# A change to a kernel

A Trainium2 kernel in Tile. Each change is traced through the code before it is run; then its result is given, and at the end why.

## The inputs

From the reference program:

~~~python
D_MODEL = 1024
BATCH = 1
SEQ = 512
DEPTH = 1
D_MIX = D_MODEL
ATT_HEADS = 8
ATT_KV_HEADS = 2
ATT_HEAD_DIM = 64
WINDOW = 128
ATT_BLOCK = 128
GLA_HEADS = 4
GLA_DK = 64
GLA_DV = 128
GLA_GATE_RANK = 16
GLA_TAU = 16.0
GLA_CHUNK = 64
PEER_HEADS = 8
PEER_QDIM = 256
N_KEYS = 128
N_EXPERTS = N_KEYS * N_KEYS
PEER_TOPK = 16
PEER_BLOCK = 128
NORM_EPS = 1e-6
ATT_Q_W = ATT_HEADS * ATT_HEAD_DIM
ATT_KV_W = ATT_KV_HEADS * ATT_HEAD_DIM
GLA_QK_W = GLA_HEADS * GLA_DK
GLA_V_W = GLA_HEADS * GLA_DV
IN_SIZES = (ATT_Q_W, ATT_KV_W, ATT_KV_W, GLA_QK_W, GLA_QK_W, GLA_V_W, GLA_V_W, GLA_GATE_RANK)
IN_WIDTH = sum(IN_SIZES)
CHUNK = 64
Q_BLOCK = 128
EPS = 1e-6
D_FF = 2816
N_MOD = 9
MLA_HEADS = 8
MLA_Q_RANK = 768
MLA_KV_RANK = 256
MLA_NOPE = 128
MLA_ROPE = 64
MLA_V = 128
ROPE_THETA = 10000.0
GDN_HEADS = 8
GDN_DK = 128
GDN_DV = 128
CONV_W = 4
N_BRANCH = 2
D_IN = sum(IN_SPLITS)
_drawn_inputs = setup_inputs
def setup_inputs(seed=0):
    out = dict(first_inputs(seed))
    for name, value in second_inputs(seed + 1).items():
        if name != "x":
            out[name + "_2"] = value
    return out
def setup_inputs(seed=0):
    import zlib
    import numpy as np
    out = dict(_drawn_inputs(seed))
    spreads = {}
    factors = {'b_ada': 3.802,
     'norm1_w': 8.0,
     'attn_sinks': 64.0,
     'gla_gate_bias': 8.0,
     'gla_norm_w': 8.0,
     'norm2_w': 8.0,
     'peer_wq': 3.906,
     'peer_subkeys': 3.896,
     'peer_u': 4.333,
     'peer_v': 3.869,
     'final_norm_w': 2.813,
     'b_ada_2': 7.28,
     'g_ffn1_2': 7.25,
     'g_mix_2': 6.02,
     'g_q_lat_2': 8.0,
     'w_uq_2': 3.418,
     'g_kv_lat_2': 8.0,
     'g_gdn_out_2': 8.0,
     'g_ffn2_2': 7.564}
    for name, (base, spread) in spreads.items():
        noise = np.random.default_rng([zlib.crc32(name.encode()), seed]).standard_normal(out[name].shape)
        drawn = base * np.exp(spread * noise) if base else spread * noise
        out[name] = __import__('jax').numpy.asarray(drawn.astype(out[name].dtype))
    for name, factor in factors.items():
        out[name] = (out[name] * factor).astype(out[name].dtype)
    return out
~~~

## The kernel

This version passes the check below. Parts that the changes do not touch are left out, as marked.

~~~python
# ... lines 1 to 5 stand in the diff
from concourse import mybir
F32 = mybir.dt.float32
F32R = mybir.dt.float32r
F16 = mybir.dt.float16
U32 = mybir.dt.uint32
I32 = mybir.dt.int32
AF = mybir.ActivationFunctionType
OP = mybir.AluOpType
AX = mybir.AxisListType
S = 512
D = 1024
NT = 4
TD = 384
NTG = TD // 32
NF = 64
EPS = 1e-6
# ... lines 22 to 26 left out
for _n, _w in (("b_ada", 48), ("norm1", 8), ("norm2", 8), ("final", 8), ("b_ada2", 72), ("g_ffn1", 8),
               ("g_mix", 8), ("g_q", 6), ("g_kv", 2), ("g_ffn2", 8), ("g_final", 8), ("gla_norm", 1),
               ("gla_bias", 2), ("g_gdn", 1), ("conv", 96), ("dt_bias", 1), ("a_log", 1), ("sinks", 8)):
# ... lines 30 to 63 left out
class Kern:
    def __init__(self, tc, ctx, I, out, stop=None):
        self.tc, self.nc, self.ctx, self.I, self.out, self.stop = tc, tc.nc, ctx, I, out, stop
        E = ctx.enter_context
        self.cp = E(tc.tile_pool(name="cp", bufs=1))
        self.wp = E(tc.tile_pool(name="wp", bufs=1))
        self.ps = E(tc.tile_pool(name="ps", bufs=2, space=bass.MemoryType.PSUM))
        self.dp = E(tc.tile_pool(name="dp", bufs=1, space=bass.MemoryType.DRAM))
        cp = self.cp
        self.xT = cp.tile([128, 8, S], F32, name="xT")
        self.hhi = cp.tile([128, 8, S], F32R, name="hhi")
        self.hlo = cp.tile([128, 8, S], F32R, name="hlo")
# ... lines 76 to 78 left out
        self.mod1 = cp.tile([128, 48], F32, name="mod1")
        self.mod2 = cp.tile([128, 72], F32, name="mod2")
        self.modc = cp.tile([128, 64], F32, name="modc")
    def bank(self, tag, bufs=2):
        return self.ps.tile([128, 512], F32, name="ps_" + tag, tag=tag, bufs=bufs)
    def v(self, name, i=None):
        o, w = VEC[name]
        return self.vec[:, o:o + w] if i is None else self.vec[:, o + i:o + i + 1]
    def cload(self, pool, name):
        o, w = COFF[name]
        t = pool.tile([128, w], F32, name="c_" + name)
        self.nc.sync.dma_start(t, self.I["cst"][:, o:o + w])
        return t
    def split(self, hi, lo, src):
        self.nc.scalar.copy(hi, src)
        self.nc.vector.tensor_sub(lo, src, hi.bitcast(F32))
    @contextmanager
    def ring(self, bufs):
        old = getattr(self, "wr", None)
        with self.tc.tile_pool(name="wr", bufs=bufs) as self.wr:
            yield
        self.wr = old
    def wload(self, src, cols=1024):
        nc = self.nc
        raw = self.wp.tile([128, 1024], F32, name="wraw", bufs=3)
        nc.sync.dma_start(raw[:, :cols], src)
        hi = self.wr.tile([128, 1024], F32R, name="whi")
        lo = self.wr.tile([128, 1024], F32R, name="wlo")
        self.split(hi[:, :cols], lo[:, :cols], raw[:, :cols])
        return hi, lo
    def mm3(self, ps, w, c0, xhi, xlo, start, stop):
        nc = self.nc
        hi, lo = w[0][:, c0:c0 + 128], w[1][:, c0:c0 + 128]
        nc.tensor.matmul(ps, hi, xhi, start=start, stop=False)
        nc.tensor.matmul(ps, hi, xlo, start=False, stop=False)
        nc.tensor.matmul(ps, lo, xhi, start=False, stop=stop)
    def proj(self, src, hi, lo, kt=8, tag="mm"):
        w = self.wload(src.rearrange("p k m -> p (k m)"), kt * 128)
        ps = self.bank(tag)
        n = hi.shape[2]
        for k in range(kt):
            self.mm3(ps[:, :n], w, k * 128, hi[:, k, :], lo[:, k, :], k == 0, k == kt - 1)
        return ps
# ... lines 122 to 133 left out
    def colsum(self, pst, c0, sq, n_step=1):
        for n in range(NT):
            c = c0 + n * n_step
            self.nc.tensor.matmul(pst[:, c:c + 1], sq[:, n * 128:(n + 1) * 128], self.ones[:, :1],
                                  start=True, stop=True)
    def rowbc(self, ps, cols):
        for n in range(NT):
            self.nc.tensor.transpose(ps[:, n * 128:(n + 1) * 128], cols[:, n:n + 1].to_broadcast([128, 128]),
                                     self.ident)
    def rstd_row(self, pool, tiles, dim, eps=EPS):
        nc = self.nc
        acc = None
        for i, x in enumerate(tiles):
            sq = pool.tile([128, S], F32, name="n_sq", bufs=2)
            nc.scalar.activation(sq, x, AF.Square)
            if acc is None:
                acc = pool.tile([128, S], F32, name="n_acc", bufs=1)
                first = sq
            elif i == 1:
                nc.vector.tensor_add(acc, first, sq)
            else:
                nc.vector.tensor_add(acc, acc, sq)
        pst = self.bank("c")
        self.colsum(pst, 0, acc)
        ss = pool.tile([128, 4], F32, name="n_ss", bufs=2)
        nc.vector.tensor_scalar(ss, pst[:, :4], 1.0 / dim, eps, op0=OP.mult, op1=OP.add)
        r = pool.tile([128, 4], F32, name="n_r", bufs=2)
        self.rsqrt(pool, r, ss, 4)
        ps = self.bank("c")
        self.rowbc(ps, r)
        return ps
    def norm_mod(self, x, hi, lo, A, B):
        nc, n = self.nc, x.shape[1]
# ... lines 167 to 180 stand in the diff
        src = self.I[name]
# ... lines 182 to 197 stand in the diff
        return r
    def resid(self, m, ps, gate):
        self.nc.vector.scalar_tensor_tensor(self.xT[:, m, :], ps, gate, self.xT[:, m, :], op0=OP.mult, op1=OP.add)
    def run(self):
        nc, tc, I = self.nc, self.tc, self.I
        nc.sync.dma_start(self.vec, I["vec"])
        o, w = COFF["ident"]
        nc.sync.dma_start(self.ident, I["cst"][:, o:o + w])
        nc.vector.memset(self.ones, 1.0)
        with tc.tile_pool(name="ada1", bufs=1) as pa:
# ... lines 208 to 220 stand in the diff
        self.norm_mod(self.xT, self.hhi, self.hlo, A, self.mod1[:, 24:32])
        self.peer()
        if self.done("peer"):
            return
        with tc.tile_pool(name="fn1", bufs=1) as p:
            R = self.rstd_row(p, [self.xT[:, k, :] for k in range(8)], D)
            for k in range(8):
                nc.vector.scalar_tensor_tensor(self.xT[:, k, :], self.xT[:, k, :], self.v("final", k), R,
                                               op0=OP.mult, op1=OP.mult)
        self.second()
    def done(self, name):
        if self.stop != name:
# ... lines 233 to 263 stand in the diff
            nc.tensor.transpose(pv[:, n * 128:(n + 1) * 128], avT[:, n * 128:(n + 1) * 128], self.ident)
        nc.scalar.copy(vt, pv.rearrange("p (n d) -> p n d", n=NT))
        for n in range(NT):
            nk = 256 if n else 128
            k0 = (n - 1) * 128 if n else 0
# ... lines 269 to 272 left out
            for g in range(2):
                gs = slice(g * 64, g * 64 + 64)
                for j2 in range(2):
                    pS = self.bank("a" if g == 0 else "b")
                    for jj in range(2):
                        j = 2 * j2 + jj
                        o = pS[:, jj * 256:jj * 256 + nk]
                        nc.tensor.matmul(o, aqT[gs, j, n * 128:(n + 1) * 128], akT[gs, k0:k0 + nk],
                                         start=True, stop=True)
                        h = 4 * g + j
                        nc.vector.tensor_tensor_reduce(P[:, h, :nk], o, mk, 1.0, self.v("sinks", h),
                                                       OP.add, OP.max, mx[:, h:h + 1])
            ng = q.tile([128, 8], F32, name="att_ng", bufs=2)
            nc.vector.tensor_scalar(ng, mx, -1.0, None, op0=OP.mult)
            es = q.tile([128, 8], F32, name="att_es", bufs=2)
            nc.vector.tensor_add(es, self.v("sinks"), ng)
            nc.scalar.activation(es, es, AF.Exp)
            sm = q.tile([128, 8], F32, name="att_sm", bufs=2)
            for h in range(8):
                nc.scalar.activation(P[:, h, :nk], P[:, h, :nk], AF.Exp, bias=ng[:, h:h + 1],
                                     accum_out=sm[:, h:h + 1])
            nc.vector.tensor_add(sm, sm, es)
            rc = q.tile([128, 8], F32, name="att_rc", bufs=2)
# ... lines 296 to 301 stand in the diff
                for kb in range(nb):
                    pT = self.bank("a" if g == 0 else "b")
                    for j in range(4):
                        nc.tensor.transpose(pT[:, j * 128:(j + 1) * 128],
                                            P[:, 4 * g + j, kb * 128:(kb + 1) * 128], self.ident)
                    PT = q.tile([128, 512], F32, name="attPT", bufs=3)
                    nc.scalar.copy(PT, pT)
                    nc.tensor.matmul(pO[gs, :], vt[:, (n - nb + 1 + kb), gs], PT,
                                     start=(kb == 0), stop=(kb == nb - 1))
            o3 = pO.rearrange("p (j t) -> p j t", j=4)
# ... lines 312 to 336 stand in the diff
        for i in range(2):
            nc.scalar.copy(kT[:, i, :], self.proj(I["w_in"][7 + i], self.hhi, self.hlo))
        for i in range(2):
            nc.scalar.mul(qT[:, i, :], self.proj(I["w_in"][9 + i], self.hhi, self.hlo), 0.125)
        vt = q.tile([128, 4, NT, 128], F32, name="g_vt")
        for h in range(4):
            gv = q.tile([128, S], F32, name="g_gv", bufs=2)
            nc.scalar.copy(gv, self.proj(I["w_in"][11 + h], self.hhi, self.hlo))
# ... lines 345 to 347 left out
            nc.scalar.copy(vt[:, h], pv.rearrange("p (n d) -> p n d", n=NT))
# ... lines 349 to 352 left out
        att = {}
        for i in range(2):
            go = q.tile([128, 2, S], F32, name="g_go")
            nc.scalar.activation(eb[:, i, :], b[:, i, :], AF.Exp, scale=T)
            nc.vector.tensor_mul(qE[:, i, :], qT[:, i, :], eb[:, i, :])
            for hh in range(2):
                att[hh] = q.tile([128, NT, 128], F32, name=f"g_att{hh}")
                nc.gpsimd.memset(att[hh], 0.0)
            for li in range(7):
                if li < 6:
                    L = GLA_LEVELS[li]
                    d = q.tile([128, S], F32, name="g_d", bufs=2)
# ... lines 365 to 367 left out
                    ref = bv[:, :, 0, L - 1:L].to_broadcast([128, nb, L])
                    nc.vector.tensor_sub(dv[:, :, 0, :], ref, bv[:, :, 0, :])
                    nc.vector.tensor_sub(dv[:, :, 1, :], bv[:, :, 1, :], ref)
                    nc.scalar.activation(d, d, AF.Exp, scale=T)
                    kl = q.tile([128, S], F32, name="g_kl", bufs=2)
                    ql = q.tile([128, S], F32, name="g_ql", bufs=2)
                    nc.gpsimd.tensor_mul(kl, kT[:, i, :], d)
                    nc.vector.tensor_mul(ql, qT[:, i, :], d)
                else:
                    kl, ql = kT[:, i, :], qT[:, i, :]
# ... lines 378 to 386 stand in the diff
            bv = b[:, i, :].rearrange("p (n l) -> p n l", l=64)
            nc.vector.tensor_sub(d.rearrange("p (n l) -> p n l", l=64), bv[:, :, 63:64].to_broadcast([128, 8, 64]), bv)
            nc.scalar.activation(d, d, AF.Exp, scale=T)
            nc.vector.tensor_mul(d, kT[:, i, :], d)
            pk = self.bank("c")
            for n in range(NT):
                nc.tensor.transpose(pk[:, n * 128:(n + 1) * 128], d[:, n * 128:(n + 1) * 128], self.ident)
            kt = q.tile([128, NT, 128], F32, name="g_kt", bufs=1)
            nc.scalar.copy(kt, pk.rearrange("p (n d) -> p n d", n=NT))
            pU = [self.bank("a"), self.bank("b")]
            for n in range(NT):
                for e in range(2):
                    es = slice(e * 64, e * 64 + 64)
                    for hh in range(2):
                        nc.tensor.matmul(pU[e][hh * 64:hh * 64 + 64, n * 128:(n + 1) * 128],
                                         kt[es, n, hh * 64:hh * 64 + 64], vt[es, 2 * i + hh, n, :],
                                         start=True, stop=True)
            St = q.tile([128, 8, 128], F32, name="g_S", bufs=1)
            for c in range(1, 8):
# ... lines 406 to 409 left out
                else:
                    nc.vector.scalar_tensor_tensor(St[:, c, :], St[:, c - 1, :],
                                                   eb[:, i, (c - 1) * 64 + 63:(c - 1) * 64 + 64], U,
                                                   op0=OP.mult, op1=OP.add)
            for hh in range(2):
                h = 2 * i + hh
                hs = slice(hh * 64, hh * 64 + 64)
                po = self.bank("c")
                for n in range(NT):
                    ts = slice(n * 128, (n + 1) * 128)
                    nc.tensor.matmul(po[:, ts], vt[:, h, n, :], att[hh][:, n, :], start=True, stop=False)
                    for e in range(2):
                        c = 2 * n + e
                        if c:
                            cs = slice(c * 64, c * 64 + 64)
                            nc.tensor.matmul(po[:, cs], St[hs, c, :], qE[hs, i, cs], start=False, stop=(e == 1))
# ... lines 426 to 432 stand in the diff
            nc.vector.tensor_scalar(ss, pst[:, :8], 1.0 / 128, EPS, op0=OP.mult, op1=OP.add)
            r = q.tile([128, 8], F32, name="g_r")
            self.rsqrt(q, r, ss, 8)
            for hh in range(2):
                h = 2 * i + hh
# ... lines 438 to 444 stand in the diff
                nc.vector.tensor_mul(t, t, go[:, hh, :])
                self.split(mhi[:, 4 + h, :], mlo[:, 4 + h, :], t)
    def peer(self):
        nc, tc, I = self.nc, self.tc, self.I
        self.act_d = self.dp.tile([NF // 4, 128, 4 * TD], F32, name="act_d")
        self.G_d = self.dp.tile([NTG, 128, 128 * 32], F32, name="G_d")
        with ExitStack() as st:
            gp = st.enter_context(tc.tile_pool(name="pga", bufs=1))
            self.idx = [gp.tile([128, 128], I32, name=f"gidx{i}") for i in range(2)]
            self.gate0 = gp.tile([128, 128], F32, name="gate0")
            self.htok = gp.tile([128, D], F32, name="htok")
            self.gacc = gp.tile([128, D], F32, name="gacc")
            ga = self.gather_steps(gp)
            with self.ring(4), tc.tile_pool(name="pe", bufs=1) as p:
                tabs = [p.tile([128, TD, 2], F16, name=f"tab{i}") for i in range(4)]
                u = self.peer_u(p)
                with tc.tile_pool(name="pt", bufs=1) as q:
                    self.peer_topk(q, tabs, u)
                with tc.tile_pool(name="pg", bufs=1) as q:
                    self.peer_gates(q, tabs, u, ga)
                for _ in u:
                    next(ga, None)
            with self.ring(7), tc.tile_pool(name="pv", bufs=1) as p:
                self.peer_v(p, ga)
            self.gather_out(gp)
    def hidden(self, i2, out):
        ps = self.proj(self.I["peer_u"][i2], self.hhi[:, :, 128:], self.hlo[:, :, 128:])
        self.nc.scalar.activation(out, ps[:, :TD], AF.Gelu)
# ... lines 473 to 485 left out
    def gather_steps(self, gp):
        nc, keep = self.nc, self.tc.keep_in_program_order
        hid = gp.tile([128, 128], F32, name="hid0")
        for k in range(128):
            g = self.gather(gp, self.I["peer_u_rows"], 0, k)
            junk = gp.tile([128, D], F16, name="gjunk", bufs=1)
            keep(nc.vector.scalar_tensor_tensor(junk, g, 1.0, self.htok, op0=OP.mult, op1=OP.mult,
                                                accum_out=hid[:, k:k + 1]))
# ... lines 494 to 496 left out
        src = self.I["peer_v"].rearrange("a b d -> (a b) d")
# ... lines 498 to 525 left out
    def peer_topk(self, q, tabs, u):
        nc, I = self.nc, self.I
# ... lines 528 to 540 left out
        for hp in range(16):
            qT = q.tile([128, S], F32, name="pqT", bufs=2)
            nc.scalar.copy(qT, self.proj(I["peer_wq"][hp], self.hhi, self.hlo))
            pz = self.bank("a")
# ... lines 545 to 564 left out
            half = q.tile([128, 2, 8, 16], U32, name="half", bufs=2)
# ... lines 566 to 640 left out
    def peer_v(self, p, ga):
        nc, I = self.nc, self.I
        acc = [self.bank(t) for t in "abc" for _ in range(2)]
# ... lines 644 to 649 left out
        def value(e, act, G):
# ... lines 651 to 654 left out
            hi = p.tile([128, TD], F32R, name="vhi", bufs=3)
            lo = p.tile([128, TD], F32R, name="vlo", bufs=3)
# ... lines 657 to 659 left out
            for t in range(3):
                for d in range(2):
                    ts, ds = slice(t * 128, t * 128 + 128), slice(d * 512, d * 512 + 512)
# ... lines 663 to 668 left out
        while stored or direct:
            if stored:
# ... lines 671 to 676 left out
                next(ga, None)
                n += 1
                if n % 4 == 0:
                    next(ga, None)
            if direct:
# ... lines 682 to 686 left out
                next(ga, None)
                value(e, da, dG)
                next(ga, None)
                if n % 3 == 0:
                    next(ga, None)
        for _ in ga:
            pass
        for t in range(3):
            for d in range(2):
                o = p.tile([128, 512], F32, name="vo", bufs=2)
                nc.scalar.copy(o, acc[2 * t + d])
                pt = self.bank("mm")
                for j in range(4):
                    nc.tensor.transpose(pt[:, j * 128:(j + 1) * 128], o[:, j * 128:(j + 1) * 128], self.ident)
                for j in range(4):
                    m = 4 * d + j
                    x = self.xT[:, m, (t + 1) * 128:(t + 2) * 128]
                    nc.vector.scalar_tensor_tensor(x, pt[:, j * 128:(j + 1) * 128], self.mod1[:, 40 + m:41 + m], x,
                                                   op0=OP.mult, op1=OP.add)
# ... lines 706 to 721 stand in the diff
        self.norm_mod(self.xT, self.hhi, self.hlo, A, m2[:, 24:32])
        self.mix2(half[:, 8:16])
        if self.done("mix2"):
            return
        A = self.amul(32, self.v("g_ffn2"), m2[:, 56:64])
        self.norm_mod(self.xT, self.hhi, self.hlo, A, m2[:, 48:56])
        self.ffn("w2", half[:, 16:24])
        with tc.tile_pool(name="fn2", bufs=1) as p:
            R = self.rstd_row(p, [self.xT[:, k, :] for k in range(8)], D)
            for k in range(8):
                o = p.tile([128, S], F32, name="fo", bufs=3)
                nc.vector.scalar_tensor_tensor(o, self.xT[:, k, :], self.v("g_final", k), R,
                                               op0=OP.mult, op1=OP.mult)
                nc.sync.dma_start(self.out[:, k, :], o)
    def ffn(self, name, gate):
        nc, tc, I = self.nc, self.tc, self.I
        with self.ring(6), tc.tile_pool(name="ff", bufs=1) as p:
            for c0, cn in ((0, 8), (8, 8), (16, 6)):
                H = []
                for f in range(c0, c0 + cn):
                    pg = self.proj(I[name + "_gate"][f], self.hhi, self.hlo)
                    sg = p.tile([128, S], F32, name="f_sg", bufs=2)
                    nc.scalar.activation(sg, pg, AF.Silu)
                    pu = self.proj(I[name + "_up"][f], self.hhi, self.hlo)
                    nc.vector.tensor_mul(sg, sg, pu)
                    hi = p.tile([128, S], F32R, name="f_hi", bufs=11)
# ... lines 748 to 753 stand in the diff
                    for k in range(cn):
                        self.mm3(ps, w, k * 128, H[k][0], H[k][1], k == 0, k == cn - 1)
                    self.resid(m, ps, gate[:, m:m + 1])
    def mix2(self, gate):
        nc, tc, I = self.nc, self.tc, self.I
        with ExitStack() as st:
            st.enter_context(self.ring(4))
            p = st.enter_context(tc.tile_pool(name="m2", bufs=1))
            ohi = p.tile([128, 8, S], F32R, name="ohi")
# ... lines 763 to 773 stand in the diff
                yhi = q.tile([128, 8, S], F32R, name="yhi")
# ... lines 775 to 781 stand in the diff
                    self.resid(m, ps, gate[:, m:m + 1])
    def gated(self, q, wo, wg, ohi, olo):
        nc = self.nc
        pg = self.proj(wg, self.hhi, self.hlo)
        t = q.tile([128, S], F32, name="gt_t", bufs=2)
        nc.scalar.activation(t, pg, AF.Tanh, scale=0.5)
        py = self.proj(wo, ohi, olo)
        nc.vector.scalar_tensor_tensor(t, t, 1.0, py, op0=OP.add, op1=OP.mult)
        return t
    def mla(self, q, ohi, olo):
        nc, tc, I = self.nc, self.tc, self.I
# ... lines 793 to 796 left out
        cos = self.cload(q, "cos")
        sin = self.cload(q, "sin")
        swap = self.cload(q, "swap")
        with tc.tile_pool(name="mlq", bufs=1) as r:
            lat = r.tile([128, 8, S], F32, name="lat")
            for k in range(8):
                nc.scalar.copy(lat[:, k, :], self.proj(I["w_in2"][k], self.hhi, self.hlo))
            self.norm_mod(lat[:, 0:6, :], qhi, qlo, self.v("g_q"), None)
            self.norm_mod(lat[:, 6:8, :], khi, klo, self.v("g_kv"), None)
        with tc.tile_pool(name="mlh", bufs=1) as r:
            self.mla_heads(r, qhi, qlo, khi, klo, cos, sin, swap, ohi, olo)
    def mla_heads(self, q, qhi, qlo, khi, klo, cos, sin, swap, ohi, olo):
        nc, I = self.nc, self.I
        def rope(ps, out):
# ... lines 811 to 820 left out
        scale = 192.0 ** -0.5
        wkv = None
        for h in range(8):
# ... lines 824 to 831 left out
            for z, dst in enumerate((kn, vT)):
                ps = self.bank("mm")
# ... lines 834 to 841 left out
            hs = slice((h % 2) * 64, (h % 2) * 64 + 64)
            pO = self.bank("c")
            for n in range(NT):
                nk = (n + 1) * 128
                ts = slice(n * 128, (n + 1) * 128)
# ... lines 847 to 850 left out
                st = q.tile([128, 4], F32, name="ml_st", bufs=3)
# ... lines 852 to 854 left out
                nc.scalar.activation(P[:, :nk], pS[:, :nk], AF.Exp, bias=st[:, 1:2], scale=scale,
                                     accum_out=st[:, 2:3])
# ... lines 857 to 867 left out
    def gdn(self, q, ohi, olo):
        nc, tc, I = self.nc, self.tc, self.I
# ... lines 870 to 874 left out
        with tc.tile_pool(name="gr", bufs=1) as r:
            reset = self.cload(r, "reset")
            R = r.tile([128, S], F32, name="d_R")
# ... lines 878 to 892 left out
            nc.vector.tensor_tensor_scan(R[0:8], reset[0:8], z, 0.0, OP.mult, OP.add)
            c8 = lambda t: t.rearrange("p (c l) -> p c l", l=64)
            nc.vector.tensor_sub(c8(R[64:72]), c8(R[0:8])[:, :, 63:64].to_broadcast([8, 8, 64]), c8(R[0:8]))
            pt = self.bank("c")
            for n in range(NT):
                nc.tensor.transpose(pt[:, n * 128:(n + 1) * 128], R[:, n * 128:(n + 1) * 128], self.ident)
            nc.scalar.copy(TM, v4(pt))
        cf = q.tile([128, 3, NT, 8], F32, name="d_cf")
        nc.scalar.activation(cf[:, 0], TM[:, :, 0:8], AF.Exp)
        nc.vector.tensor_mul(cf[:, 0], cf[:, 0], TM[:, :, 32:40])
        nc.scalar.activation(cf[:, 1], TM[:, :, 64:72], AF.Exp)
# ... lines 904 to 906 left out
        with tc.tile_pool(name="gdh", bufs=1) as r:
            self.gdn_heads(r, TM, cf, gh, causT, m1T, wm, ohi, olo)
    def gdn_heads(self, q, TM, cf, gh, causT, m1T, wm, ohi, olo):
        nc, I = self.nc, self.I
        T = lambda name, bufs=1: q.tile([128, S], F32, name=name, bufs=bufs)
        v4 = lambda t: t.rearrange("p (n k) -> p n k", n=NT)
        def silu2(dst, src):
            t = T("d_t", 2)
            nc.scalar.activation(t, src, AF.Tanh, scale=0.5)
            nc.vector.scalar_tensor_tensor(dst, t, 1.0, src, op0=OP.add, op1=OP.mult)
        for h in range(8):
            col = lambda z: cf[:, z, :, h:h + 1].to_broadcast([128, NT, 128])
            qkv = []
            for z in range(3):
# ... lines 921 to 927 stand in the diff
                    nc.vector.scalar_tensor_tensor(acc, raw[:, j:j + S], w(j), acc, op0=OP.mult, op1=OP.add)
# ... lines 929 to 935 stand in the diff
                sq = T("d_t", 2)
                nc.scalar.activation(sq, x, AF.Square)
                self.colsum(pst, 4 * z, sq)
            ss = q.tile([128, 8], F32, name="d_ss", bufs=2)
            nc.vector.tensor_scalar(ss, pst[:, :8], 0.25, EPS, op0=OP.mult, op1=OP.add)
# ... lines 941 to 944 left out
            for z, x in enumerate((q2, k2)):
                R = self.bank("c")
                self.rowbc(R, r[:, 4 * z:4 * z + 4])
                nc.vector.tensor_mul(x, x, R)
            pd = self.bank("a")
            self.rowbc(pd, TM[:, :, h])
            LT = T("d_LT", 1)
            nc.vector.tensor_tensor(v4(LT), v4(pd), TM[:, :, h:h + 1].to_broadcast([128, NT, 128]), op=OP.subtract)
            nc.vector.tensor_tensor(v4(LT), v4(LT), causT[:, None, :].to_broadcast([128, NT, 128]), op=OP.add)
# ... lines 954 to 960 stand in the diff
            for n in range(NT):
                ts = slice(n * 128, (n + 1) * 128)
                nc.tensor.matmul(pk[:, ts], k2[:, ts], k2[:, ts], start=True, stop=True)
                nc.tensor.matmul(pq[:, ts], k2[:, ts], q2[:, ts], start=True, stop=True)
            aT = T("d_aT", 2)
            nc.vector.tensor_mul(aT, LT, pq)
# ... lines 967 to 973 stand in the diff
                ts = slice(n * 128, (n + 1) * 128)
                nc.tensor.transpose(pkt[:, ts], k2[:, ts], self.ident)
            kb = T("d_kb", 1)
            kd = T("d_kd", 2)
            nc.vector.tensor_tensor(v4(kb), v4(pkt), col(0), op=OP.mult)
            nc.vector.tensor_tensor(v4(kd), v4(pkt), col(1), op=OP.mult)
            pvt = self.bank("b")
            for n in range(NT):
                ts = slice(n * 128, (n + 1) * 128)
# ... lines 983 to 989 stand in the diff
            px = self.bank("a")
# ... lines 991 to 1004 stand in the diff
                last = s == GDN_LEVELS[-1]
                for n in range(NT):
                    ts = slice(n * 128, (n + 1) * 128)
                    if not last:
                        nc.tensor.matmul(p1[:, ts], XT[:, ts], W[:, ts], start=True, stop=True)
                    nc.tensor.matmul(p2[:, ts], W[:, ts], XT[:, ts], start=True, stop=True)
                if not last:
                    nc.vector.tensor_sub(X, X, p1)
                nc.vector.tensor_sub(XT, XT, p2)
            pw = self.bank("a")
            pu = self.bank("b")
            for n in range(NT):
                ts = slice(n * 128, (n + 1) * 128)
                nc.tensor.matmul(pw[:, ts], kb[:, ts], XT[:, ts], start=True, stop=True)
                nc.tensor.matmul(pu[:, ts], XT[:, ts], vb[:, ts], start=True, stop=True)
            wT = T("d_wT", 2)
            nc.scalar.copy(wT, pw)
# ... lines 1022 to 1028 stand in the diff
                es = slice(e * 64, e * 64 + 64)
                cs = slice(c * 64, c * 64 + 64)
                ts = slice(n * 128, (n + 1) * 128)
                if c:
                    pv = self.bank("a")
                    nc.tensor.matmul(pv[es, 0:128], wT[:, cs], St, start=True, stop=True)
                    nc.vector.tensor_sub(vn[es, ts], u[es, ts], pv[es, 0:128])
                    nc.tensor.matmul(po[:, cs], St, qd[:, cs], start=True, stop=False)
                else:
                    nc.vector.tensor_copy(vn[es, ts], u[es, ts])
                nc.tensor.matmul(po[:, cs], vn[es, ts], aT[es, n * 128 + e * 64:n * 128 + e * 64 + 64],
                                 start=(c == 0), stop=True)
                if c < 7:
                    pn = self.bank("b")
                    nc.tensor.matmul(pn[:, 0:128], kd[es, ts], vn[es, ts], start=True, stop=True)
                    S2 = q.tile([128, 128], F32, name="d_S", bufs=3)
                    if c:
                        nc.vector.scalar_tensor_tensor(S2, St, ed[:, c * 64 + 63:c * 64 + 64], pn[:, 0:128],
                                                       op0=OP.mult, op1=OP.add)
# ... lines 1048 to 1050 left out
            o = T("d_o", 1)
            nc.scalar.copy(o, po)
            sq = T("d_t", 2)
            nc.scalar.activation(sq, o, AF.Square)
            pst = self.bank("c")
            self.colsum(pst, 0, sq)
# ... lines 1057 to 1060 left out
            R = self.bank("c")
# ... lines 1062 to 1070 left out
def prepare(**inp):
# ... lines 1072 to 1102 left out
    W = a["w_in"][0]
    o = np.cumsum([0, 512, 128, 128, 256, 256, 512, 512, 16])
    aq = W[:, :512].reshape(D, 2, 4, 64).transpose(0, 2, 1, 3).reshape(D, 512)
    gl = np.concatenate([W[:, o[7]:o[8]], np.zeros((D, 112), np.float32)], 1)
    W = np.concatenate([W[:, o[1]:o[2]], W[:, o[2]:o[3]], aq, gl, W[:, o[4]:o[5]], W[:, o[3]:o[4]],
                        W[:, o[5]:o[6]], W[:, o[6]:o[7]]], 1)
    d["w_in"] = _tiles(W)
    d["gate_up"] = np.ascontiguousarray(a["gla_gate_up"][0])
    W = a["w_out"][0]
# ... lines 1112 to 1124 left out
    W = a["w_in_2"][0]
# ... lines 1126 to 1131 left out
    W = a["w_uq_2"][0].reshape(768, 8, 192)
    d["w_uq"] = _tiles(np.concatenate([W[:, :, :128].reshape(768, 1024), W[:, :, 128:].reshape(768, 512)], 1))
    W = _tiles(a["w_ukv_2"][0])
# ... lines 1135 to 1139 left out
def build(nc, arrays, out_shape=(128, 8, S), stop=None):
    I = {k: nc.dram_tensor("in_" + k, v.shape, mybir.dt.from_np(v.dtype), kind="ExternalInput").ap()
# ... lines 1142 to 1154 left out
~~~

## The check

Each version is built for the chip and then run in the instruction-level simulator with its race detector on. The run must end, and the outputs must be finite and agree with the reference within bounds. A version can fail by a data race, a semaphore race, a deadlock, NaN or inf, wrong values, a read of memory that it has not written, or a refusal by the build. The simulator fills memory that was never written with NaN and refuses most reads of bytes that still belong to an earlier tile. Tile gives a tile its slot at its first write; tiles of one tag take their slots in the order in which the code first writes them, while other ready work may be reordered; a deadlock over slots is found when the kernel is built.

## Change 1, to the kernel above

~~~diff
--- before.py
+++ after.py
@@ -1,5 +1,6 @@
 import math
 from contextlib import ExitStack, contextmanager
+from itertools import chain
 import numpy as np
 import concourse.bass as bass
 import concourse.tile as tile
@@ -167,14 +168,17 @@
         with self.tc.tile_pool(name="nm", bufs=2) as p:
             R = self.rstd_row(p, [x[:, k, :] for k in range(n)], 128 * n)
             for k in range(n):
-                t = p.tile([128, S], F32, name="n_t", bufs=2)
-                nc.vector.scalar_tensor_tensor(t, x[:, k, :], A[:, k:k + 1], R, op0=OP.mult, op1=OP.mult)
-                if B is None:
-                    self.split(hi[:, k, :], lo[:, k, :], t)
-                else:
-                    nc.scalar.activation(hi[:, k, :], t, AF.Identity, bias=B[:, k:k + 1])
-                    nc.vector.scalar_tensor_tensor(lo[:, k, :], t, B[:, k:k + 1], hi[:, k, :].bitcast(F32),
-                                                   op0=OP.add, op1=OP.subtract)
+                self.mod_tile(p, x[:, k, :], hi[:, k, :], lo[:, k, :], A[:, k:k + 1],
+                              None if B is None else B[:, k:k + 1], R)
+    def mod_tile(self, p, x, hi, lo, a, b, R):
+        nc = self.nc
+        t = p.tile([128, S], F32, name="n_t", bufs=2)
+        nc.vector.scalar_tensor_tensor(t, x, a, R, op0=OP.mult, op1=OP.mult)
+        if b is None:
+            self.split(hi, lo, t)
+        else:
+            nc.scalar.activation(hi, t, AF.Identity, bias=b)
+            nc.vector.scalar_tensor_tensor(lo, t, b, hi.bitcast(F32), op0=OP.add, op1=OP.subtract)
     def ada_setup(self, pool, name):
         nc = self.nc
         c = pool.tile([128, D], F32, name="cb_" + name)
@@ -182,16 +186,18 @@
         nc.sync.dma_start(c, bass.AP(tensor=src.tensor, offset=src.offset, ap=[[0, 128], [1, D]]))
         nc.scalar.activation(c, c, AF.Silu)
         return c
-    def ada(self, pool, cs, src, bias, dst, tiles):
+    def ada_tile(self, pool, cs, src, bias, dst, m):
         nc = self.nc
+        raw = self.wp.tile([128, 1024], F32, name="wraw", bufs=3)
+        nc.sync.dma_start(raw, src[m])
+        junk = pool.tile([128, D], F16, name="ada_junk", bufs=1)
+        d = dst[:, m:m + 1]
+        nc.vector.scalar_tensor_tensor(junk, raw, 1.0, cs, op0=OP.mult, op1=OP.mult, accum_out=d)
+        nc.vector.tensor_add(d, d, bias[:, m:m + 1])
+    def ada_steps(self, pool, cs, src, bias, dst, tiles):
         for m in tiles:
-            raw = self.wp.tile([128, 1024], F32, name="wraw", bufs=3)
-            nc.sync.dma_start(raw, src[m])
-            junk = pool.tile([128, D], F16, name="ada_junk", bufs=1)
-            nc.vector.scalar_tensor_tensor(junk, raw, 1.0, cs, op0=OP.mult, op1=OP.mult,
-                                           accum_out=dst[:, m:m + 1])
-        a, b = tiles[0], tiles[-1] + 1
-        nc.vector.tensor_add(dst[:, a:b], dst[:, a:b], bias[:, a:b])
+            self.ada_tile(pool, cs, src, bias, dst, m)
+            yield
     def amul(self, o, w, scale, n=8):
         r = self.modc[:, o:o + n]
         self.nc.vector.scalar_tensor_tensor(r, scale, 1.0, w, op0=OP.add, op1=OP.mult)
@@ -208,13 +214,12 @@
             cs = self.ada_setup(pa, "c")
             for k in range(0, 8, 2):
                 nc.sync.dma_start(self.xT[:, k:k + 2, :], I["x"][:, k:k + 2, :])
-            b = self.v("b_ada")
-            self.ada(pa, cs, I["w_ada"], b, self.mod1, range(0, 8))
-            self.ada(pa, cs, I["w_ada"], b, self.mod1, range(8, 16))
-            A = self.amul(0, self.v("norm1"), self.mod1[:, 8:16])
-            self.norm_mod(self.xT, self.hhi, self.hlo, A, self.mod1[:, 0:8])
-            self.mix1(lambda: [self.ada(pa, cs, I["w_ada"], b, self.mod1, range(8 * i, 8 * i + 8))
-                               for i in (2, 3, 4, 5)])
+            c2 = self.ada_setup(pa, "c2")
+            self.side = chain(self.ada_steps(pa, cs, I["w_ada"], self.v("b_ada"), self.mod1, range(16, 48)),
+                              self.ada_steps(pa, c2, I["w_ada2"], self.v("b_ada2"), self.mod2, range(0, 24)))
+            self.mix1(pa, cs)
+            for _ in self.side:
+                pass
         if self.done("mix1"):
             return
         A = self.amul(8, self.v("norm2"), self.mod1[:, 32:40])
@@ -233,31 +238,49 @@
             return False
         self.nc.sync.dma_start(self.out, self.xT)
         return True
-    def mix1(self, side):
+    def mix1(self, pa, cs):
         nc, tc, I = self.nc, self.tc, self.I
         with ExitStack() as st:
-            st.enter_context(self.ring(4))
             p = st.enter_context(tc.tile_pool(name="m1", bufs=1))
             mhi = p.tile([128, 8, S], F32R, name="mhi")
             mlo = p.tile([128, 8, S], F32R, name="mlo")
-            with tc.tile_pool(name="m1a", bufs=1) as q:
-                self.attention(q, mhi, mlo)
-            side()
+            with self.ring(6), tc.tile_pool(name="m1a", bufs=1) as q:
+                ps = self.first_tiles(q, pa, cs)
+                self.attention(q, mhi, mlo, ps)
+            st.enter_context(self.ring(4))
             with tc.tile_pool(name="m1g", bufs=1) as q:
                 self.gla(q, mhi, mlo)
             for m in range(8):
                 ps = self.proj(I["w_out"][m], mhi, mlo)
                 self.resid(m, ps, self.mod1[:, 16 + m:17 + m])
-    def attention(self, q, mhi, mlo):
+                for _ in range(4):
+                    next(self.side, None)
+    def first_tiles(self, p, pa, cs):
+        nc, I = self.nc, self.I
+        R = self.rstd_row(p, [self.xT[:, k, :] for k in range(8)], D)
+        w = [self.wload(I["w_in"][m].rearrange("p k m -> p (k m)")) for m in range(6)]
+        ps = [self.bank(t) for t in ("mm", "a", "b") for _ in range(2)]
+        A = self.modc[:, 0:8]
+        for k in range(8):
+            for m in (k, 8 + k):
+                self.ada_tile(pa, cs, I["w_ada"], self.v("b_ada"), self.mod1, m)
+            a, b = A[:, k:k + 1], self.mod1[:, k:k + 1]
+            nc.vector.scalar_tensor_tensor(a, self.mod1[:, 8 + k:9 + k], 1.0, self.v("norm1", k),
+                                           op0=OP.add, op1=OP.mult)
+            self.mod_tile(p, self.xT[:, k, :], self.hhi[:, k, :], self.hlo[:, k, :], a, b, R)
+            for m in range(6):
+                self.mm3(ps[m], w[m], k * 128, self.hhi[:, k, :], self.hlo[:, k, :], k == 0, k == 7)
+        return ps
+    def attention(self, q, mhi, mlo, ps):
         nc, I = self.nc, self.I
         mask = self.cload(q, "attmask")
         akT = q.tile([128, S], F32, name="akT")
         avT = q.tile([128, S], F32, name="avT")
         aqT = q.tile([128, 4, S], F32, name="aqT")
-        nc.scalar.copy(akT, self.proj(I["w_in"][0], self.hhi, self.hlo))
-        nc.scalar.copy(avT, self.proj(I["w_in"][1], self.hhi, self.hlo))
+        nc.scalar.copy(akT, ps[0])
+        nc.vector.tensor_copy(avT, ps[1])
         for j in range(4):
-            nc.scalar.mul(aqT[:, j, :], self.proj(I["w_in"][2 + j], self.hhi, self.hlo), 0.125)
+            nc.scalar.mul(aqT[:, j, :], ps[2 + j], 0.125)
         vt = q.tile([128, NT, 128], F32, name="vt")
         pv = self.bank("c")
         for n in range(NT):
@@ -296,6 +319,8 @@
             nc.vector.reciprocal(rc, sm)
             for h in range(8):
                 nc.vector.tensor_scalar(P[:, h, :nk], P[:, h, :nk], rc[:, h:h + 1], None, op0=OP.mult)
+            next(self.side, None)
+            next(self.side, None)
             pO = self.bank("c")
             for g in range(2):
                 gs = slice(g * 64, g * 64 + 64)
@@ -312,25 +337,30 @@
             self.split(mhi[:, 0:4, n * 128:(n + 1) * 128], mlo[:, 0:4, n * 128:(n + 1) * 128], o3)
     def gla(self, q, mhi, mlo):
         nc, I = self.nc, self.I
-        reset = self.cload(q, "reset")
         gmask = q.tile([128, 7, 128], U32, name="gmask")
         nc.sync.dma_start(gmask.rearrange("p a b -> p (a b)"), I["gmask"])
-        gup = q.tile([16, 256], F32, name="gup")
-        nc.sync.dma_start(gup, I["gate_up"])
-        gl = q.tile([16, S], F32, name="glr")
-        nc.scalar.copy(gl, self.proj(I["w_in"][6], self.hhi, self.hlo)[:16])
         b = q.tile([128, 2, S], F32, name="g_b")
-        for i in range(2):
-            pz = self.bank("c")
-            nc.tensor.matmul(pz, gup[:, i * 128:(i + 1) * 128], gl, start=True, stop=True)
-            z = q.tile([128, S], F32, name="g_z", bufs=2)
-            nc.scalar.activation(z, pz, AF.Identity, bias=self.v("gla_bias", i))
-            e = q.tile([128, S], F32, name="g_e", bufs=2)
-            nc.scalar.activation(e, z, AF.Abs)
-            nc.scalar.activation(e, e, AF.Exp, scale=-1.0)
-            nc.scalar.activation(e, e, AF.Ln, bias=1.0)
-            nc.vector.scalar_tensor_tensor(z, z, 0.0, e, op0=OP.min, op1=OP.subtract)
-            nc.vector.tensor_tensor_scan(b[:, i, :], reset, z, 0.0, OP.mult, OP.add)
+        with self.tc.tile_pool(name="m1l", bufs=1) as r:
+            reset = self.cload(r, "reset")
+            gup = r.tile([16, 256], F32, name="gup")
+            nc.sync.dma_start(gup, I["gate_up"])
+            gl = r.tile([16, S], F32, name="glr")
+            nc.scalar.copy(gl, self.proj(I["w_in"][6], self.hhi, self.hlo)[:16])
+            for i in range(2):
+                pz = self.bank("c")
+                nc.tensor.matmul(pz, gup[:, i * 128:(i + 1) * 128], gl, start=True, stop=True)
+                z = r.tile([128, S], F32, name="g_z", bufs=2)
+                nc.scalar.activation(z, pz, AF.Identity, bias=self.v("gla_bias", i))
+                e = r.tile([128, S], F32, name="g_e", bufs=2)
+                nc.scalar.activation(e, z, AF.Abs)
+                nc.scalar.activation(e, e, AF.Exp, scale=-1.0)
+                nc.scalar.activation(e, e, AF.Ln, bias=1.0)
+                nc.vector.scalar_tensor_tensor(z, z, 0.0, e, op0=OP.min, op1=OP.subtract)
+                nc.vector.tensor_tensor_scan(b[:, i, :], reset, z, 0.0, OP.mult, OP.add)
+        with self.tc.tile_pool(name="m1h", bufs=1) as r:
+            self.gla_heads(r, gmask, b, mhi, mlo)
+    def gla_heads(self, q, gmask, b, mhi, mlo):
+        nc, I = self.nc, self.I
         T = 1.0 / 16.0
         kT = q.tile([128, 2, S], F32, name="g_kT")
         qT = q.tile([128, 2, S], F32, name="g_qT")
@@ -378,9 +408,11 @@
                 for hh in range(2):
                     hs = slice(hh * 64, hh * 64 + 64)
                     pa = self.bank("a" if hh == 0 else "b")
-                    for n in range(NT):
-                        ts = slice(n * 128, (n + 1) * 128)
-                        nc.tensor.matmul(pa[:, ts], kl[hs, ts], ql[hs, ts], start=True, stop=True)
+                    for c in range(8):
+                        cs, es = slice(c * 64, c * 64 + 64), slice(c % 2 * 64, c % 2 * 64 + 64)
+                        nc.tensor.matmul(pa[es, cs], kl[hs, cs], ql[hs, cs], start=True, stop=True)
+                    if hh:
+                        next(self.side, None)
                     nc.vector.copy_predicated(att[hh], gmask[:, li:li + 1, :].to_broadcast([128, NT, 128]),
                                               pa.rearrange("p (n t) -> p n t", n=NT))
             d = q.tile([128, S], F32, name="g_d", bufs=2)
@@ -426,7 +458,7 @@
                 nc.scalar.copy(go[:, hh, :], po)
             pst = self.bank("a")
             for hh in range(2):
-                sq = q.tile([128, S], F32, name="g_e", bufs=2)
+                sq = q.tile([128, S], F32, name="g_d", bufs=2)
                 nc.scalar.activation(sq, go[:, hh, :], AF.Square)
                 self.colsum(pst, 4 * hh, sq)
             ss = q.tile([128, 8], F32, name="g_ss")
@@ -438,7 +470,7 @@
                 R = self.bank("b")
                 self.rowbc(R, r[:, 4 * hh:4 * hh + 4])
                 pg = self.proj(I["w_in"][15 + h], self.hhi, self.hlo)
-                t = q.tile([128, S], F32, name="g_z", bufs=2)
+                t = q.tile([128, S], F32, name="g_kl", bufs=2)
                 nc.scalar.activation(t, pg, AF.Tanh, scale=0.5)
                 nc.vector.scalar_tensor_tensor(t, t, 1.0, pg, op0=OP.add, op1=OP.mult)
                 nc.vector.scalar_tensor_tensor(go[:, hh, :], go[:, hh, :], gn, R, op0=OP.mult, op1=OP.mult)
@@ -706,16 +738,20 @@
     def second(self):
         nc, tc, I = self.nc, self.tc, self.I
         m2 = self.mod2
+        half = self.modc[:, 40:64]
+        halve = lambda i, j: nc.vector.tensor_scalar(half[:, 8 * i:8 * i + 8], m2[:, 8 * j:8 * j + 8], 0.5, None,
+                                                     op0=OP.mult)
+        halve(0, 2)
+        A = self.amul(16, self.v("g_ffn1"), m2[:, 8:16])
+        self.norm_mod(self.xT, self.hhi, self.hlo, A, m2[:, 0:8])
         with tc.tile_pool(name="ada2", bufs=1) as pa:
             cs = self.ada_setup(pa, "c2")
-            for i in range(9):
-                self.ada(pa, cs, I["w_ada2"], self.v("b_ada2"), m2, range(8 * i, 8 * i + 8))
-        half = self.modc[:, 40:64]
-        for i, j in enumerate((2, 5, 8)):
-            nc.vector.tensor_scalar(half[:, 8 * i:8 * i + 8], m2[:, 8 * j:8 * j + 8], 0.5, None, op0=OP.mult)
-        A = self.amul(16, self.v("g_ffn1"), m2[:, 8:16])
-        self.norm_mod(self.xT, self.hhi, self.hlo, A, m2[:, 0:8])
-        self.ffn("w1", half[:, 0:8])
+            self.side = self.ada_steps(pa, cs, I["w_ada2"], self.v("b_ada2"), m2, range(24, 72))
+            self.ffn("w1", half[:, 0:8])
+            for _ in self.side:
+                pass
+        halve(1, 5)
+        halve(2, 8)
         if self.done("ffn1"):
             return
         A = self.amul(24, self.v("g_mix"), m2[:, 32:40])
@@ -748,6 +784,8 @@
                     lo = p.tile([128, S], F32R, name="f_lo", bufs=11)
                     self.split(hi, lo, sg)
                     H.append((hi, lo))
+                    next(self.side, None)
+                    next(self.side, None)
                 for m in range(8):
                     w = self.wload(I[name + "_down"][m][:, c0:c0 + cn, :].rearrange("p k m -> p (k m)"), cn * 128)
                     ps = self.bank("a" if m % 2 else "b")
@@ -763,11 +801,11 @@
             olo = p.tile([128, 8, S], F32R, name="olo")
             with tc.tile_pool(name="ml", bufs=1) as q:
                 self.mla(q, ohi, olo)
-            ym = st.enter_context(tc.tile_pool(name="my", bufs=1)).tile([128, 8, S], F32, name="ym")
+            ym = self.dp.tile([8, 128, S], F32, name="ym_d")
             with tc.tile_pool(name="mg1", bufs=1) as q:
                 for m in range(8):
                     t = self.gated(q, I["w_o_mla"][m], I["w_in2"][42 + m], ohi, olo)
-                    nc.vector.tensor_copy(ym[:, m, :], t)
+                    nc.scalar.dma_start(ym[m], t)
             with tc.tile_pool(name="gd", bufs=1) as q:
                 self.gdn(q, ohi, olo)
             with tc.tile_pool(name="mg2", bufs=1) as q:
@@ -775,7 +813,9 @@
                 ylo = q.tile([128, 8, S], F32R, name="ylo")
                 for m in range(8):
                     t = self.gated(q, I["w_o_gdn"][m], I["w_in2"][50 + m], ohi, olo)
-                    nc.vector.tensor_add(t, t, ym[:, m, :])
+                    y = q.tile([128, S], F32, name="ym", bufs=3)
+                    nc.sync.dma_start(y, ym[m])
+                    nc.vector.tensor_add(t, t, y)
                     self.split(yhi[:, m, :], ylo[:, m, :], t)
                 for m in range(8):
                     ps = self.proj(I["w_out2"][m], yhi, ylo)
@@ -921,7 +961,7 @@
                 raw = q.tile([128, 3 + S], F32, name="d_raw", bufs=2)
                 nc.vector.memset(raw[:, 0:3], 0.0)
                 nc.scalar.copy(raw[:, 3:], self.proj(I["w_in2"][10 + 4 * h + z], self.hhi, self.hlo))
-                acc = T("d_acc", 3)
+                acc = T("d_acc", 6)
                 w = lambda j: self.v("conv", 4 * (8 * z + h) + j)
                 nc.vector.tensor_scalar(acc, raw[:, 0:S], w(0), None, op0=OP.mult)
                 for j in range(1, 4):
@@ -929,7 +969,7 @@
                 silu2(acc, acc)
                 qkv.append(acc)
             q2, k2, v2 = qkv
-            sz = T("d_sz", 1)
+            sz = T("d_sz", 2)
             silu2(sz, self.proj(I["w_in2"][13 + 4 * h], self.hhi, self.hlo))
             pst = self.bank("c")
             for z, x in enumerate((q2, k2)):
@@ -954,7 +994,7 @@
             nc.scalar.activation(LT, LT, AF.Exp)
             ed = T("d_ed", 2)
             nc.scalar.activation(ed, pd, AF.Exp)
-            qd = T("d_qd", 1)
+            qd = T("d_qd", 2)
             nc.vector.tensor_mul(qd, q2, ed)
             pk = self.bank("a")
             pq = self.bank("b")
@@ -967,7 +1007,7 @@
             pb = self.bank("b")
             self.rowbc(pb, TM[:, :, 32 + h])
             nc.vector.tensor_mul(LT, LT, pb)
-            AT = T("d_AT", 1)
+            AT = T("d_AT", 2)
             nc.vector.tensor_mul(AT, LT, pk)
             pkt = self.bank("b")
             for n in range(NT):
@@ -983,7 +1023,7 @@
                 nc.tensor.transpose(pvt[:, ts], v2[:, ts], self.ident)
             vb = T("d_vb", 1)
             nc.vector.tensor_tensor(v4(vb), v4(pvt), col(2), op=OP.mult)
-            XT = T("d_XT", 1)
+            XT = T("d_XT", 2)
             nc.vector.tensor_tensor(v4(XT), v4(AT), m1T[:, None, :].to_broadcast([128, NT, 128]), op=OP.mult)
             nc.vector.tensor_tensor(v4(XT), self.ident[:, None, :].to_broadcast([128, NT, 128]), v4(XT),
                                     op=OP.subtract)
@@ -991,14 +1031,14 @@
             for n in range(NT):
                 ts = slice(n * 128, (n + 1) * 128)
                 nc.tensor.transpose(px[:, ts], XT[:, ts], self.ident)
-            X = T("d_X", 1)
+            X = T("d_X", 2)
             nc.scalar.copy(X, px)
             for s in GDN_LEVELS:
                 pw = self.bank("a")
                 for n in range(NT):
                     ts = slice(n * 128, (n + 1) * 128)
                     nc.tensor.matmul(pw[:, ts], AT[:, ts], X[:, ts], start=True, stop=True)
-                W = T("d_W", 1)
+                W = T("d_W", 2)
                 nc.vector.tensor_tensor(v4(W), v4(pw), wm[s][:, None, :].to_broadcast([128, NT, 128]), op=OP.mult)
                 p1 = self.bank("a")
                 p2 = self.bank("b")
@@ -1022,7 +1062,7 @@
             u = T("d_u", 2)
             nc.scalar.copy(u, pu)
             St = None
-            vn = T("d_vn", 1)
+            vn = T("d_vn", 2)
             po = self.bank("c")
             for c in range(8):
                 n, e = divmod(c, 2)
~~~

### Trace

1. Hunks in order.
- Import of `chain`.
- `norm_mod`: its body moves into `mod_tile`, with tag `n_t` at two slots.
- `ada` becomes `ada_tile` and the generator `ada_steps`; bias is added per column; tags `wraw`, `ada_junk`.
- `run`: a second broadcast row `c2`, `self.side`, and `mix1(pa, cs)`.
- `mix1`/`first_tiles`: `ring(6)` and six open PSUM groups on `mm`, `a`, `b`.
- `attention`: reads `ps[0..5]` and steps `side`.
- `gla`: scoped pool `m1l`, new `gla_heads`, and 64-wide score matmuls into `pa`; `g_e` and `g_z` renamed to `g_d` and `g_kl`.
- `second`, `ffn`: columns 24..71 of `mod2` are made during the first FFN.
- `mix2`: `ym` goes to DRAM.
- `gdn_heads`: slot counts rise for `d_acc`, `d_sz`, `d_qd`, `d_AT`, `d_XT`, `d_X`, `d_W`, `d_vn`.

2. `mod_tile` and `ada_tile`. Does `accum_out=d` reach `d` before `tensor_add(d, d, bias...)`? Both access tracked tile bytes, so Tile places the wait. Operands are `[128,1]` slices in SBUF, and `hi.bitcast(F32)` is the former operand. The suspicion closes there.

3. `first_tiles`, slots. The six `wload` calls write six `whi` and six `wlo` tiles in a ring of six. `wraw` has three slots, each freed after its split; the fourth load waits only for the first split. No matmul is needed for those splits, so no cycle forms. The `ada_tile` loads then take `wraw` in code order.

PSUM: `rstd_row` takes both `c` slots, one for `pst` and one for R. The other six banks hold `ps[0..5]`. Total eight. R is read up to k=7; the next `c` tile is `pv`, which may take the `pst` slot, already read by `ss`.

4. `first_tiles`, values. Trip k=0 makes `mod1` columns 0 and 8, then `A[:,0:1]`, then `hhi[:,0,:]`, and six `mm3` calls with `start=True`. Trip k=3 makes columns 3 and 11. Trip k=7 makes columns 7 and 15, with `stop=True`. Do the interleaved groups clear one another's bits? The Trainium skill's PSUM page says `first_mm` clears one 2 KiB bank over the written quadrants. Each group has its own bank, so each keeps its sum. The order 0=`akT`, 1=`avT`, 2..5=`aqT` matches `prepare`.

5. `side` coverage. There are 32+24=56 steps. Attention takes 2×4=8. `gla_heads` takes 2×7=14, reaching 22. The output loop takes up to four before each next `resid`. Who makes `mod1[:,16:24]` before the first `resid`? The first eight steps, in attention, are exactly columns 16..23. The trailing `for _ in self.side` completes the rest while pool `ada1` is open. `second` reads `m2` 0..23, made by the second chain. The FFN takes 2×22=44 of 48 and the tail loop four more; `halve(1,5)` and `halve(2,8)` come after. All columns have a writer.

6. GLA scores. The new lines are `for c in range(8)`, `cs, es = slice(c * 64, c * 64 + 64), slice(c % 2 * 64, c % 2 * 64 + 64)`, and `nc.tensor.matmul(pa[es, cs], kl[hs, cs], ql[hs, cs], start=True, stop=True)`.
- c=0 writes partitions 0..63, columns 0..63.
- c=1 writes partitions 64..127, columns 64..127.
- c=4 writes partitions 0..63, columns 256..319.
- c=7 writes partitions 64..127, columns 448..511.

Stationary 64×64 and moving 64×64 give a legal 64-partition output. Each `start=True` clears bits, not data, and nothing accumulates, so the written blocks are right.

7. Who reads `pa`? `nc.vector.copy_predicated(att[hh], gmask[...].to_broadcast([128, NT, 128]), pa.rearrange("p (n t) -> p n t", n=NT))`. Its source is all 128 partitions and all 512 columns. Partitions 0..63 at columns 64..127, 192..255, 320..383 and 448..511 have no writer in this tile; neither have partitions 64..127 at columns 0..63, 128..191, 256..319 and 384..447. That is half the bank.

Does the mask close it? The mask selects which elements of `att[hh]` change; the source operand still names every byte. Chunks are 64 long, so the selected pairs should lie in the written blocks, and values alone would survive. The check, however, refuses reads of bytes that still belong to an earlier tile, and the operand covers them.

Do the bytes have a previous owner? Banks `a` and `b` were fully written by `first_tiles` and again by attention's `pT` transposes. On the first trip, i=0, li=0, hh=0, the unwritten half of `pa` therefore still belongs to an earlier tile. No memset of `pa` precedes the read. The old loop wrote `pa[:, ts]` for all four n, which covered the bank. This suspicion stays open and is a read fault.

8. Renamed tags in `gla_heads`. `sq` uses `g_d` and `t` uses `g_kl`, both `[128,S]` with two slots as elsewhere. `d` is last read by the `pk` transposes, before `sq`. `m1l` closes before `m1h` opens, and `b` lives outside it in `m1g`. These close.

9. `ym` in DRAM. `nc.scalar.dma_start(ym[m], t)` writes tile m, and `nc.sync.dma_start(y, ym[m])` reads it. The Trainium skill's DMA page says a queue gives no order, only a completion semaphore does; `ym` is a tile from `self.dp`, so Tile tracks that write-then-read and adds the wait. `t` has two slots, released after the DMA.

10. SBUF in `gdn_heads`. Growth is 3+7 slots of 2048 = 20480 bytes, against 16384 freed by `ym`.
- Outside: `cp` about 52092 (with `ones` taken as 512), `wraw` 12288, ring 32768, `ohi`/`olo` 32768: 129916.
- Named head tags: 38 slots of 2048 = 77824, with about 1700 for `d_S`, the extra columns of `d_raw`, and `ss`: 79524.
- Sum: 209440.
- `TM`, `cf`, `causT`, `m1T`: 3456, giving 212896 against about 208 KiB.

The `wm` masks come on top. Their count and storage are in lines left out. Five float32 masks would add 2560 and pass the approximate 208 KiB limit. This is a real risk of refusal, but it rests on unprinted lines.

11. Attention space. Ring 49152, `m1` 32768, `ada1` 10240, `cp` and `wp` 64380: 156540. The printed `m1a` tags, norm tiles included, add about 33 KiB, plus `P`, whose slot count is left out. Two slots fit; the total cannot be closed.

12. Weighing. The half-unwritten `pa` read is met on every schedule at the first GLA level and follows wholly from printed lines. A space refusal in `gdn_heads` would come earlier, at build, but depends on the omitted masks and an approximate limit. Masked-off lanes may be exempt from the read check, which leaves some chance of passing. The forecast is a refused read of another tile's bytes at `copy_predicated`.

Verdict before the run: it reads memory that it has not written, or goes out of bounds (chance of passing: 27 in 100).

### Result

The version was refused by the build.

~~~text
ValueError: Not enough space for pool "gdh" with 78.4375 kb per partition, max_allocated=0 in MemoryType.SB. There was 75.53125 kb per partition left
  Pool allocated at kernel.py:947
  line 1191, in kernel: build(nc, arrays)
  line 1184, in build: with tile.TileContext(nc) as tc, ExitStack() as ctx:
~~~

## Trying a fix

Step 10 found this fault: the eight raised counts make pool "gdh" ask for 78.4375 kb where 75.53125 kb are left. The excess is 2.90625 kb, so two 2 kb slots must go. `d_acc` took three of the ten added; four slots still exceed the old three.

~~~diff
--- before.py
+++ after.py
@@ -962,5 +962,5 @@
                 nc.vector.memset(raw[:, 0:3], 0.0)
                 nc.scalar.copy(raw[:, 3:], self.proj(I["w_in2"][10 + 4 * h + z], self.hhi, self.hlo))
-                acc = T("d_acc", 6)
+                acc = T("d_acc", 4)
                 w = lambda j: self.v("conv", 4 * (8 * z + h) + j)
                 nc.vector.tensor_scalar(acc, raw[:, 0:S], w(0), None, op0=OP.mult)
~~~

The pool falls to 74.4375 kb and leaves 1.09375 kb. Four `d_acc` slots hold the three tiles of one head and one of the next; the old count of three already built, so no slot cycle should form. The main risk is the fault of step 7, which the refusal hid: `copy_predicated` names the unwritten half of `pa`. Whether masked lanes are exempt decides the run. Chance of passing: 48 in 100.

The patched version read memory that it had not written, or went out of bounds.

~~~text
RuntimeError: Attempt to read data for psum tensor ps_a_1210 (id: 59) accessed memory that's potentially conflicting with
  - ps_a_795 (line 84, 
~~~

### A second try, on top of the first

The run shows the space refusal gone and the fault of step 7, which it hid, now visible. The cut message says that a read of `ps_a_1210` meets bytes still held by `ps_a_795`. Change 1 narrowed the score writes to `pa[es, cs]`: even chunks fill partitions 0 to 63 in the first 64 columns of each 128, odd chunks fill partitions 64 to 127 in the last 64. That is eight blocks of 64 by 64, half the bank. `copy_predicated` still names 128 partitions by 512 columns, and its mask does not shrink the operand. The repair must read only written blocks. Two copies, one per parity, keep the narrow matmuls; `att[hh]` is zeroed beforehand. The same slip cannot occur in `pU`, whose blocks cover the bank, nor in `pv[es, 0:128]`.

~~~diff
--- before.py
+++ after.py
@@ -414,6 +414,10 @@
                     if hh:
                         next(self.side, None)
-                    nc.vector.copy_predicated(att[hh], gmask[:, li:li + 1, :].to_broadcast([128, NT, 128]),
-                                              pa.rearrange("p (n t) -> p n t", n=NT))
+                    p3 = pa.rearrange("p (n t) -> p n t", n=NT)
+                    for e in range(2):
+                        es = slice(e * 64, e * 64 + 64)
+                        nc.vector.copy_predicated(att[hh][es, :, es],
+                                                  gmask[es, li:li + 1, es].to_broadcast([64, NT, 64]),
+                                                  p3[es, :, es])
             d = q.tile([128, S], F32, name="g_d", bufs=2)
             bv = b[:, i, :].rearrange("p (n l) -> p n l", l=64)
~~~

For e=0 and e=1 the source is exactly the four even or four odd chunk blocks just written, and data, mask and output start on the same partition. Slots and space do not change. Values hold if `gmask` selects no pair outside a 64-long chunk, likely since the state `St` carries earlier chunks. The remaining risks are a refusal of the strided operands and a later hidden fault in the second layer. Chance of passing: 81 in 100.

The patched version passed the check.

The runs confirm both repairs: four `d_acc` slots fit, and the run ends clean once the copies read written blocks; the patched version was not run on a chip. The first patch cures the space refusal. The second removes the read that the check refuses. If `gmask` selects nothing outside a chunk, the masked-off bytes never reached `att[hh]`, so both forms of the copy give the same values and the second patch only quiets the check. Together the patches give up two of the three added `d_acc` slots and put two vector copies where one stood. That `gmask` selects no pair outside a chunk was a guess at left-out lines; the passing values agree with it. No other printed place needs mending.

## Why change 1 failed

An SBUF pool must fit what the pools open around it leave per partition; the build's message states it. Ten added slots of 2048 bytes, less the 16384 that moving `ym` to DRAM frees in pool `my`, are a net growth of 4096. The figures imply that the earlier kernel fitted with 1120 bytes to spare: a pool of 59840 against 60960.

The second rule is the check's refusal to read bytes that still belong to an earlier tile. It goes by what the source operand names, and the run shows that a predicate does not narrow it. Before the change, the loop over `n` with `pa[:, ts]` wrote the whole bank, which protected the full-width copy.

On a chip. The build refuses this version, so no program exists and nothing reaches a chip.

The trace in hindsight. Step 12 ranked the two faults wrongly. It called the space refusal one that "would come earlier, at build", yet forecast the `pa` read because the masks were unprinted. Step 10 stood close to its limit, and `wm[s][:, None, :].to_broadcast([128, NT, 128])` shows 128 columns per mask. A single F32 mask takes 512 bytes and passes it; five were not needed. Its slot counts were right, though its head total of 79524 is 796 bytes below the reported 80320.

Step 7 was right about the read, which the simulator refused once the pool fitted. That run also settles step 12's doubt: masked-off source bytes are not exempt from the check. The patched version stays clear of it, since `p3[es, :, es]` reads only blocks that the matmuls write.

To carry over. When a change raises slot counts in a pool nested inside long-lived pools, set the bytes added against the bytes freed and total everything open at that moment; a sum within a few hundred bytes of the limit, with a tile still uncounted, points to a refusal that comes before any simulator fault. When a change narrows what is written to a tile, every reader that the check covers, masked ones included, must name only written bytes: narrow the reader, or write the rest of what it names.
